# A change to a kernel

A Trainium2 kernel in raw Bass. Each change is traced through the code before it is run; then its result is given, and at the end why.

## The inputs

From the reference program:

~~~python
D_MODEL = 1024
BATCH = 1
SEQ = 512
DEPTH = 2
DEC_BATCH = 8
DEC_SEQ = 8
PAST_LEN = 512
PAGE_SIZE = 128
N_MIXERS = 2
N_NSA_LAYERS = (DEPTH + 1) // 2
N_GDN_LAYERS = DEPTH // 2
NSA_HEAD_DIM = 64
NSA_HEADS = D_MODEL // NSA_HEAD_DIM
NSA_KV_GROUPS = 4
NSA_Q_WIDTH = NSA_HEADS * NSA_HEAD_DIM
NSA_KV_WIDTH = NSA_KV_GROUPS * NSA_HEAD_DIM
NSA_N_KV = 6
NSA_CACHED = 4
NSA_IN = NSA_Q_WIDTH + NSA_N_KV * NSA_KV_WIDTH + 3 * NSA_HEADS
CMP_BLOCK = 32
CMP_STRIDE = 16
SEL_BLOCK = 64
SEL_TOP_N = 8
WINDOW = 512
NSA_Q_BLOCK = 64
FORCE_BONUS = 1e4
REL_BUCKETS = 32
REL_MAX_DIST = 128
GDN_HEAD_K = 128
GDN_HEAD_V = 128
GDN_QK_HEADS = D_MODEL // GDN_HEAD_K
GDN_V_HEADS = 2 * GDN_QK_HEADS
GDN_QK_W = GDN_QK_HEADS * GDN_HEAD_K
GDN_V_W = GDN_V_HEADS * GDN_HEAD_V
GDN_CONV = 4
GDN_CONV_CH = 2 * GDN_QK_W + GDN_V_W
GDN_IN = GDN_CONV_CH + GDN_V_W + 2 * GDN_V_HEADS
GDN_CHUNK = 64
FFN_HIDDEN = 4 * D_MODEL
RMS_EPS = 1e-6
NEG_INF = -1e30
~~~

The reference program's inputs, by name, type and shape:

~~~text
x_prompt: float32 [1, 512, 1024]
x_sample: float32 [8, 8, 1024]
cache_kv: float32 [1, 40, 128, 4, 4, 64]
cache_win: float32 [1, 8, 512, 2, 4, 64]
state_ssm: float32 [1, 8, 16, 128, 128]
state_conv: float32 [1, 8, 3, 4096]
page_table: int32 [8, 4]
rel_bias: float32 [32, 16]
norm_mix: float32 [2, 1024]
norm_ffn: float32 [2, 1024]
norm_final: float32 [1024]
nsa_w_in: float32 [1, 1024, 2608]
nsa_w_out: float32 [1, 1024, 1024]
nsa_cmp_w1: float32 [1, 2, 32, 64, 64]
nsa_cmp_w2: float32 [1, 2, 64, 64]
nsa_cmp_pe: float32 [1, 2, 32, 64]
gdn_w_in: float32 [1, 1024, 6176]
gdn_conv_w: float32 [1, 4, 4096]
gdn_a_log: float32 [1, 16]
gdn_dt_bias: float32 [1, 16]
gdn_norm_w: float32 [1, 128]
gdn_w_out: float32 [1, 2048, 1024]
ffn_w1: float32 [2, 1024, 4096]
ffn_w2: float32 [2, 4096, 1024]
~~~

## The kernel

This version passes the check below. Parts that the changes do not touch are left out, as marked.

~~~python
from contextlib import ExitStack
import numpy as np
import concourse.bass as bass
from concourse import mybir
F32 = mybir.dt.float32
I32 = mybir.dt.int32
ALU = mybir.AluOpType
ACT = mybir.ActivationFunctionType
AX = mybir.AxisListType.X
D = 1024
KD = D // 128
TP = 512
NSEQ, TD = 8, 8
TS = NSEQ * TD
T = TP + TS
PT = TP // 128
# ... lines 17 to 76 left out
class Tiles:
    pass
# ... lines 79 to 81 left out
def release_semaphores(S, keep=()):
# ... lines 83 to 86 left out
    S.held = kept
# ... lines 88 to 103 left out
        self.S, self.kslots = S, kslots
# ... lines 105 to 107 left out
def dense_prefetch(sp, S, nxt, prev=None):
# ... lines 109 to 114 left out
def dense_loads(sp, S, d):
# ... lines 116 to 120 left out
    def refill(unit, slot, done):
        sp.wait_ge(d.product, done)
        sp.sem_inc(d.wait_step, 1)
        src = weights[unit] if isinstance(unit, int) else weights[bass.ds(unit, 1)].rearrange("u p c -> p (u c)")
# ... lines 125 to 138 left out
def dense_products(pe, S, d, moving):
# ... lines 140 to 142 left out
    def group(it, g):
        for ks in range(d.kslots):
# ... lines 145 to 151 left out
            for m in range(2):
# ... lines 153 to 155 left out
                for k in range(KD):
# ... lines 157 to 160 left out
                    for half in range(2):
                        mm = nc.tensor.matmul(S.pairs[:, pair, half, :], w, x[:, half * HT:half * HT + HT],
# ... lines 163 to 174 left out
def dense_chunks(eng, S, d, emit, after=None):
# ... lines 176 to 180 left out
    def body(it, groups):
        for g in range(groups):
            for m in range(2):
                eng.wait_ge(ready, it * (2 * gb) + 2 * g + m + 1 + base)
                emit(it * (2 * gb) + 2 * g + m, S.pairs[:, 2 * (g % 2) + m])
# ... lines 186 to 196 left out
class Norm:
    def __init__(self, S, name, index):
# ... lines 199 to 201 left out
        self.mean = S.sem(f"{name}_mean")
        self.root = S.sem(f"{name}_root")
        self.scaled = S.sem(f"{name}_scaled")
def norm_scalar(act, S, n):
    for k in range(KD):
        S.nc.scalar.activation(S.xn[:, k], S.x[:, k], ACT.Square).then_inc(n.squared, 1)
    act.wait_ge(n.mean, 1)
    S.nc.scalar.activation(S.rstd[:, 0], S.rstd[:, 1], ACT.Sqrt).then_inc(n.root, 1)
def norm_tensor(pe, S, n):
    for k in range(KD):
        pe.wait_ge(n.squared, k + 1)
        for half in range(2):
            mm = S.nc.tensor.matmul(S.pairs[:, 0, half, :], S.ones[:], S.xn[:, k, half * HT:half * HT + HT],
# ... lines 215 to 217 left out
def norm_vector(dve, S, n):
    v = S.nc.vector
    dve.wait_ge(n.summed, 1)
    v.tensor_scalar(S.rstd[:, 1].rearrange("p (h t) -> p h t", h=2), S.pairs[:, 0], 1.0 / D, EPS, ALU.mult, ALU.add).then_inc(n.mean, 1)
    dve.wait_ge(n.root, 1)
    v.reciprocal(S.rstd[:, 1], S.rstd[:, 0]).then_inc(n.mean, 1)
    dve.wait_ge(n.mean, 2)
    for k in range(KD):
        v.scalar_tensor_tensor(out=S.xn[:, k], in0=S.x[:, k], scalar=S.normw[:, n.index * KD + k:n.index * KD + k + 1],
                               in1=S.rstd[:, 1], op0=ALU.mult, op1=ALU.mult).then_inc(n.scaled, 1)
# ... lines 228 to 439 left out
def prompt_attention_stage(S):
    nc = S.nc
    UN = PT * 4
    with ExitStack() as ctx:
# ... lines 444 to 460 left out
        sem = S.sem
# ... lines 462 to 479 left out
        def _(pool):
# ... lines 481 to 484 left out
            def body(pair, hp, m):
                pool.wait_ge(q_used, m * 2 + 1)
                pool.wait_ge(q_used, m * 2 + 2)
                for half in range(2):
                    p = slice(64 * half, 64 * half + 64)
# ... lines 490 to 493 left out
        def _(pe):
# ... lines 495 to 500 left out
            for br in range(2):
                for i in range(PT):
                    for pr in range(2):
                        mm = nc.tensor.transpose(S.ps[:, (br * PT + i) // 2, (i % 2) * 256 + pr * 128:][:, 0:128],
                                                 S.qkv[:, 14 + 4 * br + pr, 128 * i:128 * i + 128], S.c("ident"))
            mm.then_inc(vt_mm, 1)
            pe.wait_ge(vt_out, 4)
            def body(pair, hp, m):
                def qk(u):
# ... lines 510 to 564 left out
                for u in range(UN + 6):
                    if u < UN:
                        qk(u)
# ... lines 568 to 635 left out
        def _(dve):
# ... lines 637 to 639 left out
            v.tensor_scalar(cneg[:], S.c("cmp_mask"), -NEG, NEG, ALU.mult, ALU.add).then_inc(neg_set, 1)
# ... lines 641 to 644 left out
            def body(pair, hp, m):
                def bias_max(u):
# ... lines 647 to 652 left out
                    v.tensor_tensor(tail, tail, S.toep[:, bass.ds(pair * 8 + hp + 4 * half, 1), 256 - w:256]
                                    .rearrange("p a x -> p (a x)"), ALU.add).then_inc(biased, 1)
# ... lines 655 to 657 left out
                def cmp_softmax():
# ... lines 659 to 662 left out
                    v.tensor_tensor(sc, pscore, neg4, ALU.add).then_inc(cstep, 1)
                    dve.wait_ge(cstep, c0 + 1)
                    for half in range(2):
                        near = bass.AP(csc, half * 40, [[PT * 2 * 40, 128], [88, PT], [1, 16]])
                        tb = S.toep[:, bass.ds(pair * 8 + hp + 4 * half, 1), 15:256:16].broadcast_to([128, PT, 16])
                        v.tensor_tensor(near, near, tb, ALU.add).then_inc(cstep, 1)
# ... lines 669 to 673 left out
                def cmp_mask():
# ... lines 675 to 678 left out
                    v.tensor_reduce(rsum[:, :, :, 0], cprob[:], AX, ALU.add).then_inc(cstep, 1)
                def combine(i):
# ... lines 681 to 686 left out
                    v.reciprocal(r, r).then_inc(comb_step, 1)
# ... lines 688 to 697 left out
                    v.tensor_reduce(otok[:, i % 2, :].rearrange("p (h d) -> p h d", h=2),
                                    osc[:].rearrange("p (h b) d -> p h d b", b=3), AX, ALU.add).then_inc(o_tok, 1)
# ... lines 700 to 710 left out
def decode_attention_stage(S):
    nc = S.nc
    with ExitStack() as ctx:
        sb = lambda name, shape: ctx.enter_context(nc.sbuf_tensor(name, shape, F32))
        sem = S.sem
# ... lines 716 to 733 left out
        A, B, TB, TN, OB, XB = 0, 2, 4, 5, 6, 7
        zeroed, q_set, vn_mm, vn_out = sem("da_zeroed"), sem("da_q_set"), sem("da_vn_mm"), sem("da_vn_out")
        vec, cs_mm, cexp, ct_mm, ct_out = sem("da_vec"), sem("da_cs_mm"), sem("da_cexp"), sem("da_ct_mm"), sem("da_ct_out")
# ... lines 737 to 765 left out
        def _(pool):
# ... lines 767 to 771 left out
            for half in range(2):
                p = slice(64 * half, 64 * half + 64)
# ... lines 774 to 790 left out
        def _(pe):
            for br in range(2):
                for pr in range(2):
                    mm = nc.tensor.transpose(S.ps[0:TS, XB, (2 * br + pr) * 128:][:, 0:128],
                                             S.qkv[:, 14 + 4 * br + pr, TP:T], S.c("ident"))
# ... lines 796 to 825 left out
            with pe.Fori(0, NSEQ // 2) as it:
                def qk(w):
# ... lines 828 to 866 left out
                for w in range(5):
                    if w < 4:
                        qk(w)
# ... lines 870 to 875 left out
        def _(act):
# ... lines 877 to 888 left out
            with act.Fori(0, NSEQ // 2) as it:
# ... lines 890 to 900 left out
                def out_copy(b):
                    act.wait_ge(o_turned, it * 2 + b + 2)
                    for half in range(2):
                        p = slice(64 * half, 64 * half + 64)
# ... lines 905 to 916 left out
        def _(dve):
# ... lines 918 to 926 left out
            then(v.tensor_tensor(csc[:], S.ps[:, A, 0:256].rearrange("p (n c) -> p n c", n=NSEQ)[:, :, 0:NC], rowc, ALU.add))
# ... lines 928 to 930 left out
            then(v.tensor_reduce(cst[:, 1, :], csc[:], AX, ALU.add))
            then(v.reciprocal(cst[:, 2, :], cst[:, 1, :]))
# ... lines 933 to 938 left out
            mid = slice(1, 7)
# ... lines 940 to 943 left out
            for q in range(4):
                dve.wait_ge(oc_mm, q + 1)
                bank = B + q if q < 2 else TB + q - 2
                for g in range(4):
                    p = slice(32 * g, 32 * g + 32)
                    then(v.tensor_copy(oc[p, 2 * q:2 * q + 2, :], S.ps[p, bank, :].rearrange("p (n c) -> p n c", n=2)
# ... lines 950 to 955 left out
            then(v.tensor_tensor(rowb_win[:, 0:8], rowb_win[:, 0:8], S.c("win_mask"), ALU.add))
# ... lines 957 to 959 left out
            with dve.Fori(0, NSEQ // 2) as it:
                def scores(w):
# ... lines 962 to 966 left out
                    v.tensor_tensor(s_[:, 0:PAST], S.ps[:, A + w % 2, :], rowb_win[:] if br else S.rowb[:, 0:PAST],
                                    ALU.add).then_inc(cached, 1)
                    if br == 0:
                        dve.wait_ge(new_score, it * 2 + b + 3)
                    v.tensor_tensor(s_[:, PAST:PAST + TS], S.ps[:, B + b, TS * br:TS * br + TS],
                                    newb[:, bass.ds(n, 1), :].rearrange("p a t -> p (a t)"), ALU.add).then_inc(added, 1)
                    if br == 0:
                        dve.wait_ge(cached, it * 6 + 3 * b + 1)
                        v.tensor_tensor(s_[:, 0:PAST].rearrange("p (b t) -> p b t", t=64),
                                        s_[:, 0:PAST].rearrange("p (b t) -> p b t", t=64),
                                        hit[:, bass.ds(n, 1), :].rearrange("p a b -> p (a b)").unsqueeze(2)
                                        .broadcast_to([128, NBLK, 64]), ALU.add).then_inc(cached, 1)
# ... lines 979 to 982 left out
                def combine(b):
# ... lines 984 to 986 left out
                    v.reciprocal(fac[:], rsum[:, 2 * b:2 * b + 2]).then_inc(comb_step, 1)
# ... lines 988 to 990 left out
                    for g in range(4):
                        p = slice(32 * g, 32 * g + 32)
# ... lines 993 to 995 left out
                    v.tensor_tensor(osc[:, 2, :], osc[:, 0, :], osc[:, 1, :], ALU.add).then_inc(comb_step, 1)
                    dve.wait_ge(comb_step, c0 + 7)
                    dve.wait_ge(o_turned, it * 2 + b + 1)
                    v.tensor_tensor(o2[:], osc[:, 2:3, :].broadcast_to([128, 2, DH]),
                                    oc[:, bass.ds(n, 1), :].broadcast_to([128, 2, DH]), ALU.add).then_inc(comb, 1)
# ... lines 1001 to 1005 left out
def add_to_residual(S, d, moving, norm=None, nxt=None, name=""):
    nc = S.nc
    with nc.Block() as block:
# ... lines 1009 to 1017 left out
        def _(dve):
            dense_chunks(dve, S, d, lambda c, ps: nc.vector.tensor_tensor(chunk(S.x, c), chunk(S.x, c), ps, ALU.add)
# ... lines 1020 to 1067 left out
def gdn_gates_stage(S):
# ... lines 1069 to 1071 left out
    with ExitStack() as ctx:
        sb = lambda name, shape: ctx.enter_context(nc.sbuf_tensor(name, shape, F32))
        sem = S.sem
# ... lines 1075 to 1080 left out
        vec, lut, zeroed = sem("gg_vec"), sem("gg_lut"), sem("gg_zeroed")
        with nc.Block() as block:
# ... lines 1083 to 1116 left out
            def _(act):
# ... lines 1118 to 1125 left out
                for bank, dst in ((3, S.upto), (4, S.rest)):
                    nc.scalar.activation(dst[:, 0:PT, :], S.ps[:, bank, 0:16 * PT].rearrange("p (i h) -> p i h", h=GV),
                                         ACT.Exp).then_inc(lut, 1)
                    nc.scalar.activation(dst[0:TS, PT, :], S.ps[0:TS, bank, 16 * PT:16 * PT + 16], ACT.Exp).then_inc(lut, 1)
# ... lines 1130 to 1134 left out
            def _(dve):
# ... lines 1136 to 1141 left out
                    dve.wait_ge(vec, ops[0])
                tiles = lambda a: a.unsqueeze(1).broadcast_to([128, NT, GV])
                dve.wait_ge(ab_mm, 1)
                dve.wait_ge(zeroed, 1)
                then(v.tensor_copy(ab[:, 0:PT, :], S.ps[:, 2, 0:32 * PT].rearrange("p (i c) -> p i c", c=32)))
                then(v.tensor_copy(ab[0:TS, PT, :], S.ps[0:TS, 2, 32 * PT:32 * PT + 32]))
                then(v.tensor_tensor(w[0][:], ab[:, :, 0:GV], tiles(params[:, 1, :]), ALU.add))
                then(v.tensor_scalar(w[1][:], w[0][:], -1.0, None, ALU.mult))
                then(v.tensor_tensor(w[1][:], w[1][:], w[0][:], ALU.min))
                dve.wait_ge(lut, 1)
                then(v.tensor_scalar(w[1][:], w[1][:], 1.0, None, ALU.add))
                dve.wait_ge(lut, 3)
                then(v.tensor_scalar(w[0][:], w[0][:], 0.0, None, ALU.max))
                then(v.tensor_tensor(w[0][:], w[0][:], w[1][:], ALU.add))
                then(v.tensor_scalar(w[0][:], w[0][:], -1.0, None, ALU.mult))
                then(v.tensor_tensor(S.gdec[:], w[0][:], tiles(params[:, 0, :]), ALU.mult))
                then(v.tensor_tensor(gseq[:], S.gdec[0:TS, PT:PT + 1, :].broadcast_to([TS, NSEQ, GV]),
                                     S.c("seq_of")[0:TS, :].unsqueeze(2).broadcast_to([TS, NSEQ, GV]), ALU.mult))
                then(v.tensor_copy(w[2][:], S.gdec[:]))
                dve.wait_ge(lut, 8)
                then(v.tensor_tensor(S.wup[:, 0:PT, :], S.upto[:, 0:PT, :], S.beta[:, 0:PT, :], ALU.mult))
                then(v.tensor_tensor(S.wup[0:TS, PT, :], S.upto[0:TS, PT, :], S.beta[0:TS, PT, :], ALU.mult))
LEVELS = (2, 4, 8, 16, 32, 64)
SEQ_LEVELS = (2, 4)
def tile_steps(levels):
    pe = ["turned", "diff", "upto_row", "beta_row", "inv_turned"]
# ... lines 1168 to 1175 stand in the diff
    return num(pe), num(vec), num(act)
class Counted:
    def __init__(self, S, name, levels):
        self.pe, self.vec, self.act = tile_steps(levels)
        self.sem = {e: S.sem(f"{name}_{e}") for e in ("pe", "vec", "act")}
        self.order = {"pe": self.pe, "vec": self.vec, "act": self.act}
def done(instr, c, e):
    instr.then_inc(c.sem[e], 1)
def wait_step(eng, c, e, job, step=None):
    n = len(c.order[e])
    k = 0 if step is None else c.order[e][step]
    eng.wait_ge(c.sem[e], job * n + (n + k))
def flat(t, rows):
    return t[0:rows].rearrange("p j t -> p (j t)")[:, 0:4 * rows]
def head(t, j, rows):
    return flat(t, rows)[:, rows * j:rows * j + rows]
def halves(a):
    return a.rearrange("p (h t) -> p h t", h=2)
def seq_total(S, hg, j):
    return S.total_seq[:, :, bass.ds(hg * 4 + j, 1)].broadcast_to([128, NSEQ, 128])
def gdn_stage(S):
    nc = S.nc
    NCH = 8
    PRE = 3 + TP + NSEQ * (TD + 3)
    CV = PRE - 3
    with ExitStack() as ctx:
        sb = lambda name, shape: ctx.enter_context(nc.sbuf_tensor(name, shape, F32))
        sem = S.sem
        pre = sb("gdn_pre", [128, NCH, PRE])
        qkv = sb("gdn_qkv", [128, NCH, T])
        state = sb("gdn_state", [128, 4, 128])
        conv_last = sb("conv_last", [128, NCH, 27])
        small = sb("gdn_small", [128, 2, 3, 4])
        names = ("a", "t", "tt", "u", "qk", "qdec", "kb", "vb", "kdec")
        tiles = sb("gdn_tiles", [128, 2, len(names), 4, 128])
        buf = [{k: tiles[:, p, n] for n, k in enumerate(names)} for p in range(2)]
# ... lines 1212 to 1216 left out
        C = [Counted(S, f"gdn_tile{p}", LEVELS) for p in range(2)]
        Q = Counted(S, "gdn_seq", SEQ_LEVELS)
# ... lines 1219 to 1222 left out
        square, sumsq, mean, root, rstd, unit = (sem(f"gdn_{x}") for x in ("square", "sumsq", "mean", "root", "rstd", "unit"))
# ... lines 1224 to 1236 left out
        def _(sp):
            for u in range(SLOTS):
                sp.dma_start(S.ring[:, u], weights[u]).then_inc(w_in[u], 16)
            with sp.Fori(0, 4) as hg:
# ... lines 1241 to 1252 left out
                wait_step(sp, C[1], "vec", hg * 2 + 1, "state")
                sp.sem_inc(sp_step, 1)
                sp.dma_start(S.out["state"][bass.ds(hg, 1)].rearrange("a p j v -> p (a j) v"), state[:]).then_inc(state_out, 16)
# ... lines 1256 to 1281 left out
        def _(pe):
            def tile_front(c, b, i, job, levels, rows):
# ... lines 1284 to 1288 left out
                tok = slice(128 * i, 128 * i + rows)
                bank = lambda k: S.ps[0:rows, 4 * b + k, :]
                B = buf[b]
                w = 4 * rows
                upto, after = (S.c("incl_seq"), S.c("after_seq")) if seq else (S.c("incl"), S.c("after"))
                for j in range(4):
                    nc.tensor.transpose(bank(0)[:, 128 * j:128 * j + 128], qkv[:, 4 + j, tok], S.c("ident"))
                for j in range(2):
                    nc.tensor.transpose(bank(1)[:, 128 * j:128 * j + 128], qkv[:, 2 + j, tok], S.c("ident"))
                for j in range(2):
                    nc.tensor.matmul(bank(2)[:, rows * j:rows * j + rows], qkv[:, 2 + j, tok], qkv[:, 2 + j, tok],
                                     start=True, stop=True)
                for j in range(2):
                    mm = nc.tensor.matmul(bank(2)[:, rows * (2 + j):rows * (3 + j)], qkv[:, 2 + j, tok], qkv[:, j, tok],
                                          start=True, stop=True)
                done(mm, c, "pe")
                yield
                wait("vec", job, "g_rows")
                done(nc.tensor.matmul(bank(3)[:, 0:w], after[0:rows, 0:rows], flat(B["tt"], rows),
                                      start=True, stop=True), c, "pe")
                wait("vec", job, "vb")
                done(nc.tensor.matmul(S.ps[:, 4 * b, 0:w], S.ones[0:rows, :], flat(B["tt"], rows),
                                      start=True, stop=True), c, "pe")
                wait("vec", job, "kdec")
                done(nc.tensor.matmul(bank(1)[:, 0:w], after[0:rows, 0:rows], flat(B["a"], rows),
                                      start=True, stop=True), c, "pe")
                yield
                wait("vec", job, "it")
                for j in range(4):
                    mm = nc.tensor.transpose(bank(3)[:, rows * j:rows * j + rows], head(B["tt"], j, rows),
                                             S.c("ident")[0:rows, 0:rows])
                done(mm, c, "pe")
                yield
                for n, lv in enumerate(levels):
                    if n == 0:
                        wait("act", job, "inv")
                    else:
                        wait("vec", job, f"it{levels[n - 1]}")
                    for j in range(4):
                        mm = nc.tensor.matmul(bank(0)[:, rows * j:rows * j + rows], head(B["a"], j, rows),
                                              head(B["t"], j, rows), start=True, stop=True)
# ... lines 1330 to 1338 stand in the diff
                    done(mm, c, "pe")
                    yield
                wait("vec", job, f"it{levels[-1]}")
                for j in range(4):
                    mm = nc.tensor.matmul(S.ps[:, 4 * b + 3, rows * j:rows * j + rows], B["kb"][0:rows, j, :],
                                          head(B["tt"], j, rows), start=True, stop=True)
                done(mm, c, "pe")
                yield
            def tile_back(c, b, i, job):
                B = buf[b]
                bank = lambda k: S.ps[:, 4 * b + k, :]
                col = lambda j: slice(128 * j, 128 * j + 128)
                wait_step(pe, c, "act", job, "kcum")
                if i:
                    prev = C[1 - b]
                    wait_step(pe, prev, "vec", job if b else job - 1, "state")
                for j in range(4):
                    mm = nc.tensor.matmul(bank(0)[:, col(j)], B["tt"][:, j, :], B["vb"][:, j, :], start=True, stop=i == 0)
# ... lines 1357 to 1371 stand in the diff
                done(mm, c, "pe")
            for c in (*C, Q):
                pe.sem_inc(c.sem["pe"], len(c.pe))
            pe.sem_inc(zm_used, 1)
            pe.sem_inc(ue_used, 1)
            with pe.Fori(0, 4) as hg:
                for u in range(SLOTS):
                    pe.wait_ge(w_in[u], hg * 16 + 16)
                    for m in range(2):
                        pair = 2 * (u % 2) + m
                        if u < 2:
                            wait_step(pe, Q, "act", hg)
                            wait_step(pe, Q, "vec", hg)
                        else:
                            pe.wait_ge(chunk_out, hg * (2 * NCH) + 2 * (2 * (u - 2) + m) + 4)
                        for k in range(KD):
                            for half in range(2):
                                mm = nc.tensor.matmul(S.pairs[:, pair, half, :],
                                                      S.ring[:, u, k * 256 + m * 128:k * 256 + m * 128 + 128],
                                                      S.xn[:, k, half * HT:half * HT + HT], start=k == 0, stop=k == KD - 1)
                        mm.then_inc(product, 1)
                for q in range(4):
                    pe.wait_ge(square, hg * 4 + q + 1)
                    pe.wait_ge(chunk_out, hg * (2 * NCH) + 2 * NCH + 2)
                    for half in range(2):
                        mm = nc.tensor.matmul(S.pairs[:, q, half, :], S.ones[:], sq[:, q % 2, half * HT:half * HT + HT],
                                              start=True, stop=True)
                    mm.then_inc(sumsq, 1)
                pe.wait_ge(unit, hg * 4 + 4)
                pe.wait_ge(silu, hg * (2 * NCH) + 2 * NCH)
                for pr in range(2):
                    for p in range(2):
                        wait_step(pe, C[p], "act", hg * 2 + pr)
                        wait_step(pe, C[p], "vec", hg * 2 + pr)
                    a = tile_front(C[0], 0, 2 * pr, hg * 2 + pr, LEVELS, 128)
                    b = tile_front(C[1], 1, 2 * pr + 1, hg * 2 + pr, LEVELS, 128)
                    for _ in a:
# ... lines 1409 to 1414 stand in the diff
                for _ in tile_front(Q, 0, PT, hg, SEQ_LEVELS, TS):
                    pass
                B = buf[0]
                pe.wait_ge(seq_in, hg * 16 + 16)
                pe.sem_inc(pe_step, 1)
                for j in range(4):
                    cols = slice(128 * j, 128 * j + 128)
                    pe.wait_ge(zm_k, hg * 4 + j + 1)
                    pe.sem_inc(pe_step, 1)
                    pe.wait_ge(zm_q, hg * 4 + j + 1)
                    pe.sem_inc(pe_step, 1)
                    for n in range(NSEQ):
                        mm = nc.tensor.matmul(S.ps[:, 4, cols], zm[:, n, :], seq_state[:, j, n, :],
                                              start=j == 0 and n == 0, stop=False, skip_group_check=True)
                    mm.then_inc(zm_used, 1)
                    mm = nc.tensor.matmul(S.ps[0:TS, 4, cols], head(B["tt"], j, TS), B["vb"][0:TS, j, :], start=False,
                                          stop=True, skip_group_check=True)
                done(mm, Q, "pe")
                wait_step(pe, Q, "vec", hg, "u")
                pe.sem_inc(pe_step, 1)
                for j in range(4):
                    mm = nc.tensor.matmul(S.ps[TS:128, 4, 128 * j:128 * j + 128], head(B["qk"], j, TS), B["u"][0:TS, j, :],
                                          start=False, stop=True, skip_group_check=True)
                done(mm, Q, "pe")
                for j in range(4):
                    for h in range(2):
# ... lines 1441 to 1451 left out
                pe.sem_inc(Q.sem["pe"], 1)
                wait_step(pe, Q, "vec", hg, "normed")
                pe.sem_inc(pe_step, 1)
                for j in range(4):
                    mm = nc.tensor.transpose(S.ps[:, 3, TS * j:TS * j + TS], B["kb"][TS:128, j, :],
                                             S.c("ident")[TS:128, TS:128])
                done(mm, Q, "pe")
        @block.scalar
        def _(act):
            a_ = nc.scalar
            def tile_front(c, b, i, job, rows):
                B = buf[b]
                w = 4 * rows
                wait_step(act, c, "pe", job, "diff")
                wait_step(act, c, "vec", job, "beta_diag")
                done(a_.activation(flat(B["t"], rows), S.ps[0:rows, 4 * b + 3, 0:w], ACT.Exp), c, "act")
                wait_step(act, c, "pe", job, "upto_row")
                done(a_.activation(B["u"][:].rearrange("p j t -> p (j t)")[:, 0:w], S.ps[:, 4 * b, 0:w], ACT.Exp), c, "act")
                yield
                wait_step(act, c, "pe", job, "inv_turned")
                done(a_.activation(flat(B["t"], rows), S.ps[0:rows, 4 * b + 3, 0:w], ACT.Copy), c, "act")
                yield
                if rows == 128:
                    wait_step(act, c, "pe", job, "kcum")
                    done(a_.activation(B["a"][:].rearrange("p j t -> p (j t)"), S.ps[:, 4 * b + 3, :], ACT.Copy, scale=-1.0),
                         c, "act")
                yield
            def tile_out(c, b, i, job, hg, rows):
                B = buf[b]
                r = slice(0, 128) if rows == 128 else slice(TS, 128)
# ... lines 1482 to 1493 stand in the diff
            with act.Fori(0, 4) as hg:
                for k in range(NCH):
                    act.wait_ge(product, hg * NCH + k + 1)
                    if k == 0:
                        act.wait_ge(seq_out_seen, hg + 1)
                    bank = 2 * (k % 4)
                    flatp = S.ps[:, bank:bank + 2, :]
                    a_.activation(pre[:, k, 3:3 + HT], flatp[:, 0, 0:HT], ACT.Copy).then_inc(act_own, 1)
                    a_.activation(pre[:, k, 3 + HT:3 + TP], flatp[:, 1, 0:TP - HT], ACT.Copy).then_inc(chunk_out, 1)
                    a_.activation(pre[:, k, 3 + TP:].rearrange("p (n t) -> p n t", t=TD + 3)[:, :, 3:],
                                  flatp[:, 1, TP - HT:HT].rearrange("p (n t) -> p n t", t=TD), ACT.Copy).then_inc(chunk_out, 1)
                for k in range(NCH):
                    act.wait_ge(conv, hg * NCH + k + 1)
                    if k == 0:
                        wait_step(act, Q, "pe", hg)
                        wait_step(act, C[1], "pe", hg * 2)
                    a_.activation(qkv[:, k, 0:TP], cv[:, k % 2, 0:TP], ACT.Silu).then_inc(silu, 1)
                    a_.activation(qkv[:, k, TP:T].rearrange("p (n t) -> p n t", t=TD),
                                  cv[:, k % 2, TP + 3:].rearrange("p (n t) -> p n t", t=TD + 3)[:, :, 0:TD],
                                  ACT.Silu).then_inc(silu, 1)
                for q in range(4):
                    act.wait_ge(silu, hg * (2 * NCH) + 2 * NCH)
                    if q >= 2:
                        act.wait_ge(sumsq, hg * 4 + q - 1)
# ... lines 1518 to 1531 stand in the diff
                act.wait_ge(zm_zero, 1)
                for j in range(4):
                    act.wait_ge(zm_used, hg * 4 + j + 1)
                    z = a_.activation(bass.AP(zm, 0, [[NSEQ * 128, 128], [128 + TD, NSEQ], [1, TD]]),
                                      S.ps[:, 3, TS * j:TS * j + TS].rearrange("p (n t) -> p n t", t=TD), ACT.Copy, scale=-1.0)
# ... lines 1537 to 1543 stand in the diff
            def tile_front(c, b, i, job, hg, levels, rows):
                seq = rows < 128
                B = buf[b]
                w = 4 * rows
                tok = slice(128 * i, 128 * i + rows)
                bank = lambda k: S.ps[0:rows, 4 * b + k, 0:w].rearrange("p (j t) -> p j t", j=4)
                sq_ = lambda k: flat(B[k], rows).rearrange("p (j t) -> p j t", j=4)
                value = lambda a: a[0:rows, i, bass.ds(hg * 4, 4)]
                mask = lambda name: S.c(name)[0:rows, 0:rows].unsqueeze(1).broadcast_to([rows, 4, rows])
                incl = mask("incl_seq" if seq else "incl")
                wide_ = lambda a, n: value(a).unsqueeze(2).broadcast_to([rows, 4, n])
                own = lambda step: wait_step(dve, c, "vec", job, step)
                wait_step(dve, c, "pe", job)
                if seq:
                    wait_step(dve, C[0], "pe", hg * 2 + 2)
                    wait_step(dve, C[0], "act", hg * 2 + 2)
                else:
                    wait_step(dve, Q, "pe", hg)
                    wait_step(dve, Q, "act", hg)
                done(v.tensor_tensor(sq_("tt"), incl, wide_(S.gdec, rows), ALU.mult), c, "vec")
                done(v.tensor_tensor(sq_("a"), mask("ident"), wide_(S.beta, rows), ALU.mult), c, "vec")
                wait_step(dve, c, "pe", job, "turned")
                kd = S.ps[0:rows, 4 * b + 1, 0:256].rearrange("p (a v) -> p a v", a=2).unsqueeze(2).broadcast_to([rows, 2, 2, 128])
                pairs = lambda a: a.rearrange("p (a e) v -> p a e v", e=2)
                done(v.tensor_tensor(B["vb"][0:rows], S.ps[0:rows, 4 * b, :].rearrange("p (j v) -> p j v", j=4),
                                     wide_(S.beta, 128), ALU.mult), c, "vec")
                done(v.tensor_tensor(pairs(B["kb"][0:rows]), kd, pairs(wide_(S.wup, 128)), ALU.mult), c, "vec")
                done(v.tensor_tensor(pairs(B["kdec"][0:rows]), kd, pairs(wide_(S.rest, 128)), ALU.mult), c, "vec")
                yield
                kk = S.ps[0:rows, 4 * b + 2, 0:2 * rows].rearrange("p (a t) -> p a t", a=2).unsqueeze(2).broadcast_to([rows, 2, 2, rows])
                qk = S.ps[0:rows, 4 * b + 2, 2 * rows:4 * rows].rearrange("p (a t) -> p a t", a=2).unsqueeze(2).broadcast_to([rows, 2, 2, rows])
                wait_step(dve, c, "act", job, "decay")
                wait_step(dve, c, "pe", job, "beta_row")
                done(v.tensor_tensor(pairs(sq_("a")), kk, pairs(sq_("t")), ALU.mult), c, "vec")
                own("a0")
                done(v.tensor_tensor(sq_("a"), sq_("a"), bank(1), ALU.mult), c, "vec")
                done(v.tensor_tensor(pairs(sq_("qk")), qk, pairs(sq_("t")), ALU.mult), c, "vec")
                own("qk0")
                done(v.tensor_tensor(sq_("qk"), sq_("qk"), incl, ALU.mult), c, "vec")
                wait_step(dve, c, "act", job, "upto")
                done(v.tensor_tensor(pairs(B["qdec"][:].rearrange("p j t -> p (j t)")[:, 0:w].rearrange("p (j t) -> p j t", j=4)),
                                     qkv[:, 0:2, tok].unsqueeze(2).broadcast_to([128, 2, 2, rows]),
                                     pairs(B["u"][:].rearrange("p j t -> p (j t)")[:, 0:w].rearrange("p (j t) -> p j t", j=4)),
                                     ALU.mult), c, "vec")
                own("a")
                done(v.tensor_tensor(sq_("tt"), sq_("a"), mask("pair_t"), ALU.mult), c, "vec")
                own("it0")
                done(v.tensor_tensor(sq_("tt"), sq_("tt"), mask("ident"), ALU.add), c, "vec")
                yield
                for n, lv in enumerate(levels):
                    wait_step(dve, c, "pe", job, f"p{lv}")
                    done(v.tensor_tensor(sq_("u"), bank(0), mask(f"merge{lv}"), ALU.mult), c, "vec")
                    yield
# ... lines 1597 to 1603 stand in the diff
            def norm_out(c, b, job, rows):
                r = slice(0, 128) if rows == 128 else slice(TS, 128)
                bank = 4 * b + 1 if rows == 128 else 4
                B = buf[b]
                n = rows
# ... lines 1609 to 1627 stand in the diff
                else:
                    done(v.tensor_tensor(state[:], state[:], S.total[:, i, bass.ds(hg * 4, 4)].unsqueeze(2)
                                         .broadcast_to([128, 4, 128]), ALU.mult), c, "vec")
# ... lines 1631 to 1637 stand in the diff
                dve.wait_ge(chunk_out, hg * (2 * NCH) + 2)
                dve.wait_ge(seq_out_seen, hg + 1)
                v.memset(pre[:, :, 0:3], 0.0).then_inc(hist_set, 1)
                v.tensor_copy(pre[:, :, 3 + TP:].rearrange("p c (n t) -> p c n t", t=TD + 3)[:, :, :, 0:3],
                              S.hist[:, bass.ds(hg * NCH, NCH), :].rearrange("p c (n t) -> p c n t", t=3)).then_inc(hist_set, 1)
                dve.wait_ge(hist_set, hg * 2 + 2)
                for k in range(NCH):
                    dve.wait_ge(chunk_out, hg * (2 * NCH) + 2 * k + 4)
                    if k >= 2:
                        dve.wait_ge(silu, hg * (2 * NCH) + 2 * k - 2)
                    tap = lambda t: S.convw[:, bass.ds(hg * (4 * NCH) + (4 * k + t), 1)]
                    c_ = cv[:, k % 2, 0:CV]
                    v.tensor_scalar(c_, pre[:, k, 0:CV], tap(0), None, ALU.mult).then_inc(conv1, 1)
                    for t in range(1, 4):
                        dve.wait_ge(conv1, hg * (3 * NCH) + 3 * k + t)
# ... lines 1653 to 1666 stand in the diff
                    b = tile_front(C[1], 1, 2 * pr + 1, hg * 2 + pr, hg, LEVELS, 128)
                    for _ in a:
# ... lines 1669 to 1674 stand in the diff
                dve.wait_ge(zm_zero, 1)
                qd = B["qdec"][:].rearrange("p j t -> p (j t)")
                for j in range(4):
                    dve.wait_ge(zm_used, hg * 4 + j + 1)
                    v.tensor_copy(bass.AP(zm, TS, [[NSEQ * 128, 128], [128 + TD, NSEQ], [1, TD]]),
                                  qd[:, TS * j:TS * j + TS].rearrange("p (n t) -> p n t", t=TD)).then_inc(zm_q, 1)
                wait_step(dve, Q, "pe", hg, "value")
                done(v.tensor_copy(B["u"][0:TS], S.ps[0:TS, 4, :].rearrange("p (j v) -> p j v", j=4)), Q, "vec")
                wait_step(dve, Q, "vec", hg, "u")
                wait_step(dve, Q, "pe", hg, "out")
                done(v.tensor_tensor(seq_state[:, 0], seq_state[:, 0], seq_total(S, hg, 0), ALU.mult), Q, "vec")
                for j in range(1, 4):
                    v.tensor_tensor(seq_state[:, j], seq_state[:, j], seq_total(S, hg, j), ALU.mult).then_inc(seq_decayed, 1)
                for j in range(4):
                    dve.wait_ge(ue_used, hg * 4 + j + 1)
                    v.tensor_tensor(ue, B["u"][0:TS, j:j + 1, :].broadcast_to([TS, NSEQ, 128]),
                                    S.c("seq_of")[0:TS, :].unsqueeze(2).broadcast_to([TS, NSEQ, 128]), ALU.mult).then_inc(ue_set, 1)
                    if j == 0:
                        wait_step(dve, Q, "vec", hg, "state_decayed")
                        dve.wait_ge(seq_decayed, hg * 3 + 3)
                    for h in range(2):
                        dve.wait_ge(seq_mm, hg * 8 + 2 * j + h + 1)
                        part = seq_state[:, j, 4 * h:4 * h + 4, :]
                        v.tensor_tensor(part, part, S.ps[:, 6 + h, :].rearrange("p (n v) -> p n v", n=4),
# ... lines 1699 to 1705 stand in the diff
    gated = S.sem("gdn_gated")
    with ExitStack() as ctx:
        z = ctx.enter_context(nc.sbuf_tensor("silu_z", [128, 2, 2, HT], F32))
        with nc.Block() as block:
            @block.sync
            def _(sp):
                dense_loads(sp, S, d)
                dense_prefetch(sp, S, S.dense["gdn_out"], d)
            @block.tensor
            def _(pe):
                dense_products(pe, S, d, lambda k: S.xn[:, k])
            @block.scalar
            def _(act):
                slot = [0]
                def emit(c, ps):
                    b = slot[0] % 2
                    slot[0] += 1
                    act.wait_ge(gated, c + 1)
                    nc.scalar.activation(z[:, b], ps, ACT.Silu).then_inc(d.bank_free, 1)
                dense_chunks(act, S, d, emit)
            @block.vector
            def _(dve):
                dve.sem_inc(gated, 2)
                slot = [0]
                def emit(c, ps):
                    b = slot[0] % 2
# ... lines 1732 to 1735 left out
def build(nc, dram, out):
    S = Tiles()
    S.nc, S.dram, S.out = nc, dram, out
    with ExitStack() as ctx:
        S.held = []
        S.sem = lambda name: new_semaphore(S, name)
        sb = lambda name, shape, dt=F32: ctx.enter_context(nc.sbuf_tensor(name, shape, dt))
        S.ps = ctx.enter_context(nc.psum_tensor("ps", [128, 8, 512], F32))
        S.pairs = S.ps[:].rearrange("p (a b) c -> p a b c", b=2)[:, :, :, 0:HT]
        S.x = sb("x", [128, KD, T])
        S.xn = sb("xn", [128, KD, T])
        S.ring = sb("ring", [128, SLOTS, 8 * 256])
        S.rstd = sb("rstd", [128, 2, T])
        S.ones = sb("ones", [128, 128])
        S.cst = sb("cst", [128, dram["cst"].shape[1]])
        S.c = lambda name: S.cst[:, CCOL[name][0]:CCOL[name][1]]
        S.normw = sb("normw", [128, 5 * KD])
        S.line_dram = nc.dram_tensor("line_scratch", [H, LREV], F32)
        S.gate_dram = nc.dram_tensor("gate_scratch", [TS, 3 * H], F32)
        S.dense = DenseStages(S, {"nsa_in": 1, "nsa_out": 1, "up0": 1, "down0": 4, "gdn_z": 1, "gdn_out": 2,
                                  "up1": 1, "down1": 4})
# ... lines 1757 to 1858 left out
OUTS = {
# ... lines 1860 to 1863 left out
    "state": (4, 128, 4, 128),
# ... lines 1865 to 1877 left out
def results(o):
# ... lines 1879 to 1886 left out
    ssm_p = o["state"].transpose(0, 2, 1, 3).reshape(1, 1, GV, 128, 128)
# ... lines 1888 to 1893 left out
~~~

## The check

Each version is built for the chip and then run in the instruction-level simulator with its race detector on. The run must end, and the outputs must be finite and agree with the reference within bounds. A version can fail by a data race, a semaphore race, a deadlock, NaN or inf, wrong values, a read of memory that it has not written, or a refusal by the build. The simulator fills memory that was never written with NaN and refuses most reads of bytes that still belong to an earlier tile. The race detector takes semaphore waits and drains, with what follows from them, as order. Queue order serves between TensorE's matmuls and transposes, except in the row-tile case below; on another engine it does not order a compute instruction's write after an earlier compute instruction's read, whatever the distance. It also counts as data races, when nothing orders them, two engines on one PSUM bank and 32-partition quadrant, reads included; two matmuls from different row tiles of one tiling mode into one bank and quadrant; and two Pool instructions in which different Q7 cores both read or both write the same 16 partitions, the cores being counted from each operand's start partition. A wait on an engine's compute instruction covers its earlier compute instructions. Most reads of SBUF or PSUM bytes last written under another tensor's name are refused, padding included.

## Change 1, to the kernel above

~~~diff
--- before.py
+++ after.py
@@ -1168,8 +1168,9 @@
     vec = ["g_rows", "beta_diag", "vb", "kb", "kdec", "a0", "a", "qk0", "qk", "qdec", "it0", "it"]
     for b in levels:
         pe += [f"p{b}", f"q{b}"]
-        vec += [f"u{b}", f"i{b}", f"it{b}"]
-    pe += ["kcum", "value", "out", "state", "out_turned"]
+        vec += [f"u{b}", f"i{b}", f"it{b}"] if b != levels[-1] else [f"u{b}", f"it{b}"]
+    pe += ["kcum", "value", "out", "state", "out_turned"] if levels == SEQ_LEVELS else [
+        "kcum", "value", "state_read", "state", "out", "out_turned"]
     vec += ["u", "state_decayed", "state", "square_sum", "mean", "rstd", "normed"]
     act = ["decay", "upto", "inv", "kcum", "square", "root", "out"]
     num = lambda names: {name: i + 1 for i, name in enumerate(names)}
@@ -1330,9 +1331,10 @@
                     done(mm, c, "pe")
                     yield
                     wait("vec", job, f"u{lv}")
-                    for j in range(4):
-                        nc.tensor.matmul(bank(1)[:, rows * j:rows * j + rows], head(B["tt"], j, rows),
-                                         head(B["u"], j, rows), start=True, stop=True)
+                    if n + 1 < len(levels):
+                        for j in range(4):
+                            nc.tensor.matmul(bank(1)[:, rows * j:rows * j + rows], head(B["tt"], j, rows),
+                                             head(B["u"], j, rows), start=True, stop=True)
                     for j in range(4):
                         mm = nc.tensor.matmul(bank(2)[:, rows * j:rows * j + rows], head(B["u"], j, rows),
                                               head(B["tt"], j, rows), start=True, stop=True)
@@ -1357,15 +1359,26 @@
                     if i:
                         mm = nc.tensor.matmul(bank(0)[:, col(j)], B["a"][:, j, :], state[:, j, :], start=False, stop=True)
                 done(mm, c, "pe")
+                if i:
+                    for j in range(4):
+                        mm = nc.tensor.matmul(bank(1)[:, col(j)], B["qdec"][:, j, :], state[:, j, :], start=j == 0,
+                                              stop=False, skip_group_check=True)
+                    done(mm, c, "pe")
+                else:
+                    wait_step(pe, c, "pe", job, "value")
+                    pe.sem_inc(c.sem["pe"], 1)
                 wait_step(pe, c, "vec", job, "u")
-                for j in range(4):
-                    if i:
-                        nc.tensor.matmul(bank(1)[:, col(j)], B["qdec"][:, j, :], state[:, j, :], start=True, stop=False)
-                    mm = nc.tensor.matmul(bank(1)[:, col(j)], B["qk"][:, j, :], B["u"][:, j, :], start=i == 0, stop=True)
-                done(mm, c, "pe")
                 for j in range(4):
                     mm = nc.tensor.matmul(bank(2)[:, col(j)], B["kdec"][:, j, :], B["u"][:, j, :], start=True, stop=True)
                 done(mm, c, "pe")
+                for j in range(4):
+                    mm = nc.tensor.matmul(bank(1)[:, col(j)], B["qk"][:, j, :], B["u"][:, j, :], start=i == 0, stop=True,
+                                          skip_group_check=True)
+                done(mm, c, "pe")
+            def tile_turn(c, b, job):
+                B = buf[b]
+                bank = lambda k: S.ps[:, 4 * b + k, :]
+                col = lambda j: slice(128 * j, 128 * j + 128)
                 wait_step(pe, c, "vec", job, "normed")
                 for j in range(4):
                     mm = nc.tensor.transpose(bank(3)[:, col(j)], B["kb"][:, j, :], S.c("ident"))
@@ -1409,6 +1422,8 @@
                         next(b)
                     tile_back(C[0], 0, 2 * pr, hg * 2 + pr)
                     tile_back(C[1], 1, 2 * pr + 1, hg * 2 + pr)
+                    tile_turn(C[0], 0, hg * 2 + pr)
+                    tile_turn(C[1], 1, hg * 2 + pr)
                 wait_step(pe, C[0], "act", hg * 2 + 2)
                 wait_step(pe, C[0], "vec", hg * 2 + 2)
                 pe.sem_inc(pe_step, 1)
@@ -1482,12 +1497,15 @@
                 bank = 4 * b + 1 if rows == 128 else 4
                 wait_step(act, c, "pe", job, "out")
                 done(a_.activation(B["kb"][r].rearrange("p j v -> p (j v)"), S.ps[r, bank, :], ACT.Square), c, "act")
+                yield
                 wait_step(act, c, "vec", job, "mean")
                 done(a_.activation(small[r, b, 0, :], small[r, b, 1, :], ACT.Sqrt), c, "act")
+                yield
                 wait_step(act, c, "pe", job, "out_turned")
                 done(a_.activation(S.o[:, bass.ds(hg * 4, 4), 128 * i:128 * i + rows],
                                    S.ps[:, 4 * b + 3, 0:4 * rows].rearrange("p (j t) -> p j t", j=4), ACT.Copy,
                                    scale=S.gnormw[:, 0:1]), c, "act")
+                yield
             for c in (*C, Q):
                 act.sem_inc(c.sem["act"], len(c.act))
             act.sem_inc(chunk_out, 2)
@@ -1518,14 +1536,16 @@
                     a_.activation(sq[:, q % 2], qkv[:, q], ACT.Square).then_inc(square, 1)
                 for q in range(4):
                     act.wait_ge(mean, hg * 4 + q + 1)
-                    a_.activation(S.rstd[:, 0], S.rstd[:, 1], ACT.Sqrt).then_inc(root, 1)
+                    a_.activation(S.rstd[:, q % 2], S.rstd[:, q % 2], ACT.Sqrt).then_inc(root, 1)
                 for pr in range(2):
                     a = tile_front(C[0], 0, 2 * pr, hg * 2 + pr, 128)
                     b = tile_front(C[1], 1, 2 * pr + 1, hg * 2 + pr, 128)
                     for _ in a:
                         next(b)
-                    tile_out(C[0], 0, 2 * pr, hg * 2 + pr, hg, 128)
-                    tile_out(C[1], 1, 2 * pr + 1, hg * 2 + pr, hg, 128)
+                    a = tile_out(C[0], 0, 2 * pr, hg * 2 + pr, hg, 128)
+                    b = tile_out(C[1], 1, 2 * pr + 1, hg * 2 + pr, hg, 128)
+                    for _ in a:
+                        next(b)
                 for _ in tile_front(Q, 0, PT, hg, TS):
                     pass
                 wait_step(act, Q, "pe", hg, "kcum")
@@ -1537,7 +1557,8 @@
                     z.then_inc(zm_k, 1)
                 act.wait_ge(zm_k, hg * 4 + 4)
                 act.sem_inc(Q.sem["act"], 1)
-                tile_out(Q, 0, PT, hg, hg, TS)
+                for _ in tile_out(Q, 0, PT, hg, hg, TS):
+                    pass
         @block.vector
         def _(dve):
             v = nc.vector
@@ -1597,7 +1618,8 @@
                     wait_step(dve, c, "pe", job, f"q{lv}")
                     if n == 0:
                         wait_step(dve, c, "act", job, "inv")
-                    done(v.tensor_tensor(sq_("t"), sq_("t"), bank(1), ALU.add), c, "vec")
+                    if n + 1 < len(levels):
+                        done(v.tensor_tensor(sq_("t"), sq_("t"), bank(1), ALU.add), c, "vec")
                     done(v.tensor_tensor(sq_("tt"), sq_("tt"), bank(2), ALU.add), c, "vec")
                     own(f"it{lv}")
                     yield
@@ -1609,19 +1631,23 @@
                 own = lambda step: wait_step(dve, c, "vec", job, step)
                 wait_step(dve, c, "act", job, "square")
                 done(v.tensor_reduce(small[r, b, 0, :], B["kb"][r], AX, ALU.add), c, "vec")
+                yield
                 own("square_sum")
                 done(v.tensor_scalar(small[r, b, 1, :], small[r, b, 0, :], 1.0 / 128, EPS, ALU.mult, ALU.add), c, "vec")
+                yield
                 wait_step(dve, c, "act", job, "root")
                 done(v.reciprocal(small[r, b, 2, :], small[r, b, 0, :]), c, "vec")
+                yield
                 own("rstd")
                 done(v.tensor_tensor(B["kb"][r], S.ps[r, bank, :].rearrange("p (j v) -> p j v", j=4),
                                      small[r, b, 2, :].unsqueeze(2).broadcast_to([r.stop - r.start, 4, 128]), ALU.mult), c, "vec")
+                yield
             def tile_back(c, b, i, job, hg):
                 B = buf[b]
                 bank = lambda k: S.ps[:, 4 * b + k, :].rearrange("p (j v) -> p j v", j=4)
                 wait_step(dve, c, "pe", job, "value")
                 done(v.tensor_copy(B["u"][:], bank(0)), c, "vec")
-                wait_step(dve, c, "pe", job, "out")
+                wait_step(dve, c, "pe", job, "state_read")
                 if i == 0:
                     dve.wait_ge(state_seen, hg + 1)
                     done(v.memset(state[:], 0.0), c, "vec")
@@ -1631,7 +1657,6 @@
                 wait_step(dve, c, "pe", job, "state")
                 wait_step(dve, c, "vec", job, "state_decayed")
                 done(v.tensor_tensor(state[:], state[:], bank(2), ALU.add), c, "vec")
-                norm_out(c, b, job, 128)
             for c in (*C, Q):
                 dve.sem_inc(c.sem["vec"], len(c.vec))
             with dve.Fori(0, 4) as hg:
@@ -1653,14 +1678,18 @@
                         i = v.scalar_tensor_tensor(out=c_, in0=pre[:, k, t:t + CV], scalar=tap(t), in1=c_,
                                                    op0=ALU.mult, op1=ALU.add)
                         i.then_inc(conv1 if t < 3 else conv, 1)
+                def guard(q):
+                    dve.wait_ge(sumsq, hg * 4 + q + 1)
+                    v.tensor_scalar(halves(S.rstd[:, q % 2]), S.pairs[:, q], 1e-6, None, ALU.add).then_inc(mean, 1)
+                guard(0)
                 for q in range(4):
-                    dve.wait_ge(sumsq, hg * 4 + q + 1)
-                    v.tensor_scalar(halves(S.rstd[:, 1]), S.pairs[:, q], 1e-6, None, ALU.add).then_inc(mean, 1)
+                    if q < 3:
+                        guard(q + 1)
                     dve.wait_ge(root, hg * 4 + q + 1)
-                    v.reciprocal(S.rstd[:, 1], S.rstd[:, 0]).then_inc(rstd, 1)
+                    v.reciprocal(S.rstd[:, q % 2], S.rstd[:, q % 2]).then_inc(rstd, 1)
                     dve.wait_ge(rstd, hg * 4 + q + 1)
                     v.scalar_tensor_tensor(out=qkv[:, q], in0=qkv[:, q], scalar=128 ** -0.5 if q < 2 else 1.0,
-                                           in1=S.rstd[:, 1], op0=ALU.mult, op1=ALU.mult).then_inc(unit, 1)
+                                           in1=S.rstd[:, q % 2], op0=ALU.mult, op1=ALU.mult).then_inc(unit, 1)
                     dve.wait_ge(unit, hg * 4 + q + 1)
                 for pr in range(2):
                     a = tile_front(C[0], 0, 2 * pr, hg * 2 + pr, hg, LEVELS, 128)
@@ -1669,6 +1698,10 @@
                         next(b)
                     tile_back(C[0], 0, 2 * pr, hg * 2 + pr, hg)
                     tile_back(C[1], 1, 2 * pr + 1, hg * 2 + pr, hg)
+                    a = norm_out(C[0], 0, hg * 2 + pr, 128)
+                    b = norm_out(C[1], 1, hg * 2 + pr, 128)
+                    for _ in a:
+                        next(b)
                 for _ in tile_front(Q, 0, PT, hg, hg, SEQ_LEVELS, TS):
                     pass
                 B = buf[0]
@@ -1699,7 +1732,8 @@
                                         ALU.add).then_inc(seq_add, 1)
                 dve.wait_ge(seq_add, hg * 8 + 8)
                 dve.sem_inc(Q.sem["vec"], 1)
-                norm_out(Q, 0, hg, TS)
+                for _ in norm_out(Q, 0, hg, TS):
+                    pass
 def gdn_out_stage(S):
     nc = S.nc
     d = S.dense["gdn_z"]
~~~

### Trace

1. Hunks in order.
- `tile_steps`: `vec` loses `i{last}`. The `pe` tail for C becomes kcum, value, state_read, state, out, out_turned; for Q it is unchanged.
- PE levels: the bank(1) product is skipped on the last level.
- PE `tile_back`: qdec×state goes into bank(1) before the `u` wait, kdec×u into bank(2) follows, then qk×u into bank(1). The turn moves to `tile_turn`.
- PE main: both backs run, then both turns.
- Act: `tile_out` becomes a generator with 3 yields, and the Sqrt works in place on `S.rstd[:, q % 2]`.
- DVE: no last `t` add, `norm_out` is a generator with 4 yields, `tile_back` waits `state_read`, `guard(q)` alternates rstd halves, and norm_out runs after both backs.

2. Do the counts match the increments? C has 5+12+6 = 23 pe names. PE increments: turned, diff, upto_row, beta_row, inv_turned, twelve p/q, kcum, value, state_read (matmul or `pe.sem_inc`), state, out, out_turned = 23. C vec has 12 + 5·3 + 2 + 7 = 36. DVE posts 12 in the front, u/i/it five times, u64 and it64, then u, state_decayed, state and four in norm_out = 36. Q has 5+4+5 = 14 pe names in the old order: value, out, the `sem_inc`, out_turned. Q vec drops i4 in both places. The list order matches the code order throughout.

3. Is the last-level `t` needed? After p64 the products use `head(B["tt"])` and `B["tt"]` only. The next writer of `t` is Act's decay Exp, behind the next job's `diff`, which PE issues after the vec and act job waits. The loss of `i64` removes no wait, since `own("it64")` stays and PE waits `it64` before kcum.

4. Bank(1) accumulation, i = 1. qdec×state has `start=j == 0`. j=0 clears the has_written bits of the whole bank in all four quadrants and overwrites columns 0–127. j=1..3 find clear bits and overwrite. Afterwards all 512 columns have bits set. kdec×u has start=True but lands in bank(2), and a clear reaches only its own bank, as the Trainium skill's PSUM page states. qk×u with start=False then adds. For i = 0, each j has start=True on its own columns; a clear removes bits, not data, and nothing adds later. M is 128, so no partition is partial. Values are right.

5. Does the early write of bank(1) meet a reader? DVE's last bank(1) read is the i32 add, before it32; PE has waited it64. The previous job's Square and normed reads of bank(1) are behind PE's `wait_step(pe, C[p], "act"/"vec", hg*2+pr)`. During state_read DVE may read bank(0). During `out` on bank(1) DVE may read bank(2). Act enters bank(1) only at `out`, and DVE's normed read follows Act's root, hence its Square. No pair shares a bank.

6. Does DVE overwrite `state` too soon? The decay waits `state_read`, and both PE reads of state (a×state, qdec×state) precede that increment. kdec×u reads no state. The add waits PE `state` and its own `state_decayed`.

7. The removed norm_out held DVE waits between C[0]'s state add and C[1]'s decay, which reads it. What orders them now? PE's `tile_back` for C[1] waits `prev` vec "state" before its value products, and DVE waits C[1] `value` and `state_read`. The chain add → PE → DVE orders it. For b=0, pr=1, PE waits C[1] job-1 "state". At i=0 the memset waits `state_seen`, which follows SP's store, itself behind C[1] "state"; the old PE reads lie before C[0]'s value.

8. i = 0 increment: PE waits its own `value`, then the sequencer posts state_read. The kdec product comes later in program order and behind vec "u". With base n=23, value is base+19, state_read base+20, state base+21. No other increment can reach base+20 first.

9. Deadlock? PE: back0 (needs DVE u), back1 (needs state of C[0]), turn0 (normed of C[0]), turn1. DVE: back0 needs value, state_read, state, all before PE's out0; back1 likewise. norm rounds: square_sum a, b need Act squares, which need out0 and out1. Mean a, b follow; Act roots a, b; reciprocals a, b; normed a, b. Act round 3 needs turn0, then turn1. No wait looks ahead. Generators: norm_out a yields 4 times, so b reaches its fourth yield after normed; Act's 3 likewise. Nothing is left unissued.

10. Shared scratch under interleaving. `small[r, b, …]` is split by b, and `kb` by `buf[b]`. Act's Square overwrites kb after `out`, which covers the kcum read. DVE's normed write over kb follows `own("square_sum")` transitively through mean, root, rstd. PE's turn writes bank(3) after kcum was copied, since tile_back waited act "kcum"; Act's out read is cleared by the next front's act wait.

11. Q after the pair: it uses buf[0] and banks 0–3, with C[0] waits printed. Bank 4 was C[1]'s bank(0), and bank 7 was read by Act's C[1] out. PE writes bank 4 after `zm_k`, an Act instruction later than tile_out of C[1], so all those reads are covered. Bank 4's DVE read (u copy) precedes Q's vec steps. The lines defining `ue`, `zm` and SP's seq_state load are left out, so nothing is decided on them.

12. rstd halves. guard(0) writes half 0. q=0: guard(1) writes half 1; root 1; reciprocal of half 0; wait rstd; product; wait unit 1. q=1: guard(2) writes half 0, whose last read is behind unit 1. q=2: guard(3) writes half 1, behind unit 2. q=3: no guard. Next hg, guard(0) is behind the earlier unit waits. Act's in-place Sqrt q waits mean hg·4+q+1; DVE posts means in order, and the reciprocal waits root. Can guard(q+1) block? It needs sumsq q+2; PE needs only `square` (and chunk_out), and Act's four squares precede its roots, needing at most sumsq 2. It closes. PE writes pair q+2 in other banks than the pair being read. In-place operands are identical SBUF ranges, 2×288 = 576, legal for both engines.

13. Weighing: no fault found. The riskiest access is DVE's C[1] decay of `state` right behind C[0]'s add, closed by PE's `wait_step(pe, prev, "vec", job if b else job - 1, "state")` with DVE's `value` wait; next is the split bank(1) group, closed by `start=j == 0`. The forecast is a pass, with remaining risk in unseen aliases.

Verdict before the run: it passes the check (chance of passing: 88 in 100).

### Result

The version passed the check.

## Why change 1 passed

A near version failed with a semaphore race:

~~~text
SemaphoreRace: DVE (I-6768) waits for semaphore $111 gdn_tile0_pe >= 42, which can be met by PE (I-5236) (incremented it to 41), PE (I-5248) (incremented it to 42) and also by PE (I-5236) (incremented it to 41), PE (I-5249) (incremented it to 43): on hardware the wait may pass after either.
~~~

From that version to this one:

~~~diff
--- before.py
+++ after.py
@@ -1366,4 +1366,5 @@
                     done(mm, c, "pe")
                 else:
+                    wait_step(pe, c, "pe", job, "value")
                     pe.sem_inc(c.sem["pe"], 1)
                 wait_step(pe, c, "vec", job, "u")
~~~

The place most easily broken is the `i == 0` tile. It has no state product, so PE makes up the `state_read` count with a bare `pe.sem_inc(c.sem["pe"], 1)`. The `value` count before it is posted by a matmul on completion. A sequencer instruction waits only for earlier work to be dispatched, as the Trainium skill's page "PSUM — Partial Sum Buffer" says of a nop, so the bare increment could land first. The line `wait_step(pe, c, "pe", job, "value")` forces the order.

The near version lacks only that line. Its message has DVE wait for `gdn_tile0_pe >= 42`. For C, `pe` has 23 names and `value` is the 19th, so job 0 waits for 23 + 19 = 42. The count 41 is `kcum` (I-5236). From there either I-5248 or I-5249 can supply the next increment; likely these are the last value matmul and the bare increment. DVE's `v.tensor_copy(B["u"][:], bank(0))` could then start before the value products finish. The rule comes from the message, and the skill page gives the mechanism.

With the line, 42 can come only from the matmul and 43 only from the increment. In the `i` nonzero branch both counts are matmul completions, so no such line is needed.

On a chip. No chip run of this version is shown, and a pass in the simulator leaves that open.

The trace in hindsight. Step 8 decided it: it quotes the self-wait's effect, "PE waits its own `value`, then the sequencer posts state_read", and its base+19, base+20 and base+21 recount correctly with n = 23. The counts of 23, 36 and 14 in step 2 also hold. Step 13 names the decay of `state` as the riskiest access; the near run shows the bare increment to be one a single missing line breaks. In step 7, that `state_seen` follows SP's store rests on left-out lines. Step 11 left `ue`, `zm` and the sequence-state load undecided; the pass settles these for the checker only.

To carry over. Where a bare `sem_inc` stands in for a skipped engine instruction's count, check that the same engine first drains, or waits for the preceding completion increment on that semaphore, for the increment of a later compute instruction of its own, or for something that comes after the wait which that preceding increment is to meet.
